# A change to a kernel

A Trainium2 kernel in Tile. Each change is traced through the code before it is run; then its result is given, and at the end why.

## The inputs

From the reference program:

~~~python
D_MODEL = 1024
BATCH = 1
SEQ = 256
DEPTH = 1
MEM_LEN = 256
MOBA_HEADS = 8
MOBA_HEAD_DIM = 64
MOBA_BLOCK = 256
MOBA_TOPK = 3
FOX_HEADS = 8
FOX_HEAD_DIM = 64
MEM_HEADS = 4
MEM_HEAD_DIM = 128
Q_BLOCK = 128
ROPE_THETA = 500000.0
ROPE_FRACTION_DIV = 4
N_BRANCHES = 3
D_FF = ((-((-8 * D_MODEL) // 3)) + 255) // 256 * 256
NORM_EPS = 1e-6
MOBA_WIDTH = MOBA_HEADS * MOBA_HEAD_DIM
FOX_WIDTH = FOX_HEADS * FOX_HEAD_DIM
MEM_WIDTH = MEM_HEADS * MEM_HEAD_DIM
IN_SIZES = (MOBA_WIDTH,) * 3 + (FOX_WIDTH,) * 3 + (FOX_HEADS, MEM_WIDTH) + (D_MODEL,) * N_BRANCHES
D_IN = sum(IN_SIZES)
DEPTH_2 = 2
N_MIXERS = 4
N_HEADS = 8
HEAD_DIM = D_MODEL // N_HEADS
ROPE_THETA_2 = 10000.0
HG_CHUNK = 64
DA_HALF = HEAD_DIM // 2
NSA_GROUPS = 2
NSA_HPG = N_HEADS // NSA_GROUPS
CMP_BLOCK = 32
CMP_STRIDE = 16
SLC_BLOCK = 64
SLC_TOPK = 16
WINDOW = 512
NSA_Q_BLOCK = 64
D_FF_2 = 2816
N_EXPERTS = 8
TOP_K = 2
D_FF_EXPERT = 3584
MOE_BLOCK = 128
LN_EPS = 1e-5
NEG = -1e30
FORCE = 1e9
def setup_inputs(seed=0):
    out = dict(first_inputs(seed))
    for name, value in second_inputs(seed + 1).items():
        if name != "x":
            out[name + "_2"] = value
    return out
def setup_inputs(seed=0):
    import zlib
    import numpy as np
    out = dict(_drawn_inputs(seed))
    spreads = {}
    factors = {'g_q_moba': 3.436,
     'g_k_moba': 3.294,
     'g_q_fox': 2.888,
     'g_k_fox': 3.195,
     'g_q_mem': 7.426,
     'g_k_mem': 5.38,
     'g_mem': 3.672,
     'hg_lb_2': 8.0,
     'hg_norm_g_2': 8.0,
     'da_norm_g_2': 8.0}
    for name, (base, spread) in spreads.items():
        noise = np.random.default_rng([zlib.crc32(name.encode()), seed]).standard_normal(out[name].shape)
        drawn = base * np.exp(spread * noise) if base else spread * noise
        out[name] = jnp.asarray(drawn.astype(out[name].dtype))
    for name, factor in factors.items():
        out[name] = (out[name] * factor).astype(out[name].dtype)
    return out
~~~

## The kernel

This version passes the check below. Parts that the changes do not touch are left out, as marked.

~~~python
import math
from contextlib import ExitStack
import numpy as np
import concourse.bass as bass
import concourse.tile as tile
from concourse import mybir
from concourse._compat import with_exitstack
F32 = mybir.dt.float32
F32R = mybir.dt.float32r
BF16 = mybir.dt.bfloat16
U32 = mybir.dt.uint32
I32 = mybir.dt.int32
AF = mybir.ActivationFunctionType
ALU = mybir.AluOpType
AX = mybir.AxisListType
PSUM = bass.MemoryType.PSUM
D = 1024
S = 256
KD = D // 128
DFF = 2816
NE = 8
DFE = 3584
NCH = DFE // 512
NEG = -1e30
LAM_INIT = 0.8 - 0.6 * math.exp(-0.3 * 1)
ALPHA = 4.0 ** 0.25
MS = {mybir.EngineType.Activation, mybir.EngineType.DVE}
LOGEXP = "natural_log_exp_and_others"
C_ID, C_ONES, C_BLK, C_MISC, C_KEEP = 0, 128, 256, 384, 416
C_F1, C_RM, C_COSM, C_SINM, C_CAUS, C_F1E = 416, 416, 544, 800, 1056, 1184
C_HM, C_HME = 1184, 1824
C_DA, C_RD, C_COSD, C_SIND, C_DAE = 1824, 1824, 1952, 2208, 2464
C_RT, C_STRI, C_IOTA, C_N = 2464, 2464, 2592, 2720
P_QM, P_KM, P_QF, P_KF, P_QC, P_KC, P_HN, P_DN, P_BF, P_LAM, P_LB, P_N = 0, 1, 2, 3, 4, 5, 6, 7, 8, 9, 13, 37
def constants():
# ... lines 36 to 62 left out
    c[:, C_CAUS:C_CAUS + 128] = np.where(p[None, :] <= p[:, None], 0.0, NEG)
    for i, b in enumerate((32, 16, 8, 4, 2)):
        same = p[:, None] // b == p[None, :] // b
        c[:, C_HM + 128 * i:C_HM + 128 * (i + 1)] = (
# ... lines 67 to 93 left out
    def cols8(w, c0, n):
        out.extend((w, None, 0, 8, c, 256) for c in range(c0, c0 + n, 256))
    def cols4(w, c0, n, rows=D):
        out.extend((w, None, k, 4, c, 512) for c in range(c0, c0 + n, 512) for k in range(0, rows, 512))
    def rows2(w, r0=0, n=D):
        out.extend((w, None, k, 2, 0, D) for k in range(r0, r0 + n, 256))
    def ffn(g, u, d):
        for f in range(0, DFF, 256):
            cols8(g, f, 256)
            cols8(u, f, 256)
            if f:
                rows2(d, f - 256, 256)
        rows2(d, DFF - 256, 256)
# ... lines 107 to 135 left out
    for e in range(NE):
        for c in range(NCH + 1):
            if c < NCH:
                out.extend((w, e, k, 4, c * 512, 512) for w in ("moe_w_gate_2", "moe_w_up_2") for k in (0, 512))
            if c:
                out.extend(("moe_w_down_2", e, (c - 1) * 512 + r, 2, 0, D) for r in (0, 256))
    return out, first
class Stream:
    def __init__(self, nc, src, kinds, raw, hi, lo):
        self.nc, self.src, self.kinds = nc, src, kinds
        self.rings = {"r": list(raw), "h": list(hi), "l": list(lo)}
        self.turn = {"r": 0, "h": 0, "l": 0}
        self.loaded, self.parts = {}, {}
        self.seek(0)
    def seek(self, i):
        self.n_load = self.n_split = self.n_use = i
    def grow(self, kind, more):
        self.turn[kind] = len(self.rings[kind])
        self.rings[kind] = self.rings[kind] + list(more)
    def _tile(self, kind, dtype):
        ring = self.rings[kind]
        p = ring[self.turn[kind] % len(ring)]
        self.turn[kind] += 1
        return p.tile([128, 2048], dtype, tag="w" + kind, name="w" + kind, bufs=ring.count(p))
    def load(self, n):
        while self.n_load < n:
            t = self._tile("r", F32)
            self.nc.sync.dma_start(out=t, in_=self.src[self.n_load])
            self.loaded[self.n_load] = t
            self.n_load += 1
    def _split(self):
        self.load(min(len(self.kinds), self.n_split + 1 + len(self.rings["r"])))
        t = self.loaded.pop(self.n_split)
        h, l = self._tile("h", F32R), self._tile("l", F32R)
        self.nc.scalar.activation(out=h, in_=t, func=AF.Copy)
        self.nc.vector.tensor_tensor(l, t, h.bitcast(F32), op=ALU.subtract)
        self.parts[self.n_split] = (h, l)
        self.n_split += 1
    def ahead(self, n):
        while self.n_split < min(len(self.kinds), self.n_use + n):
            self._split()
    def get(self, ahead=None):
        self.ahead(len(self.rings["h"]) if ahead is None else ahead + 1)
        k = self.kinds[self.n_use][3]
        h, l = self.parts.pop(self.n_use)
        self.n_use += 1
        return (h.rearrange("p (k c) -> p k c", k=k), l.rearrange("p (k c) -> p k c", k=k))
@with_exitstack
def tile_kernel(ctx: ExitStack, tc: tile.TileContext, cst, par, wst, x, mem, g_mix, g_mem, g_ffn, w_forget,
                moe_w_router, ln_g, ln_b, out, dbg=None):
    nc = tc.nc
    V, A, T = nc.vector, nc.scalar, nc.tensor
    kinds, first_expert = plan()
    pool = lambda name, bufs=1, **k: ctx.enter_context(tc.tile_pool(name=name, bufs=bufs, **k))
    const = pool("const")
    wp = pool("wp")
    W = Stream(nc, wst, kinds, [wp] * 2, [wp] * 4, [wp] * 4)
    sm = pool("sm", 2)
    mo = pool("router")
    act = pool("act", 2)
    psA = pool("psA", 4, space=PSUM)
    psB = pool("psB", 4, space=PSUM)
    def pa(name="pa"):
        return psA.tile([128, 512], F32, tag="A", name=name)
    def pb(name="pb"):
        return psB.tile([128, 512], F32, tag="B", name=name)
    def half(ps):
        return ps.rearrange("p (b t) -> p b t", b=2)
    def dump(name, ap):
        if dbg is not None and name in dbg:
            nc.sync.dma_start(out=dbg[name], in_=ap)
            return dbg.get("stop") == name
    c1 = ctx.enter_context(ExitStack())
    f1 = c1.enter_context(tc.tile_pool(name="f1", bufs=1))
    cs = const.tile([128, C_KEEP], F32, name="cs")
    pr = const.tile([128, P_N], F32, name="pr")
    res = const.tile([128, 2, D], F32, name="res")
    identb = const.tile([128, 128], BF16, name="identb")
    causb = const.tile([128, 128], BF16, name="causb")
    cf = f1.tile([128, C_F1E - C_F1], F32, name="cf")
    memt = f1.tile([128, 2, D], F32, tag="mg", name="memt")
    wf = f1.tile([128, KD, 8], F32, name="wf")
    def bcast(row):
        t = sm.tile([128, D], F32, tag="gb", name="gb", bufs=2)
        nc.sync.dma_start(out=t, in_=row.partition_broadcast(128))
        return t
    A.preload_act_table_set(LOGEXP)
    nc.sync.dma_start(out=memt[:, 0], in_=mem[0:128, :])
    gb_mem = bcast(g_mem)
    nc.sync.dma_start(out=cs, in_=cst[:, 0:C_KEEP])
    nc.sync.dma_start(out=memt[:, 1], in_=mem[128:256, :])
    ident = cs[:, C_ID:C_ID + 128]
    ones = cs[:, C_ONES:C_ONES + 128]
    blk = cs[:, C_BLK:C_BLK + 128]
    eps6 = cs[:, C_MISC + 18:C_MISC + 19]
    eps5 = cs[:, C_MISC + 19:C_MISC + 20]
    def logexp_after(ins):
        with tc.issue_after(ins.ins):
            A.preload_act_table_set(LOGEXP)
    def rstd_small(ms, scale, eps):
        v, r, w = (sm.tile([128, 1], F32, tag=n, name=n, bufs=4) for n in ("nv", "nr", "nw"))
        V.tensor_scalar(out=v, in0=ms, scalar1=scale, scalar2=eps, op0=ALU.mult, op1=ALU.add)
        A.activation(out=r, in_=v, func=AF.Ln)
        A.activation(out=r, in_=r, func=AF.Exp, scale=-0.5)
        V.scalar_tensor_tensor(out=w, in0=v, scalar=r, in1=r, op0=ALU.mult, op1=ALU.mult)
        V.tensor_scalar(out=w, in0=w, scalar1=-0.5, scalar2=1.5, op0=ALU.mult, op1=ALU.add)
        V.tensor_tensor(w, w, r, op=ALU.mult)
        return w
    def evac_split(hi, lo, ps):
        A.activation(out=hi, in_=ps, func=AF.Copy)
        V.tensor_tensor(lo, ps, hi.bitcast(F32), op=ALU.subtract)
    def new_x():
        return (act.tile([128, KD, S], F32R, tag="xh", name="xh"), act.tile([128, KD, S], F32R, tag="xl", name="xl"))
    def to_fm(X, src, t, c, bank):
        ps = bank("tp").rearrange("p (k c) -> p k c", k=4)
        for k in range(4):
            T.transpose(ps[:, k], src[:, k * 128:k * 128 + 128], ident)
        r, tk = slice(4 * c, 4 * c + 4), slice(t * 128, t * 128 + 128)
        evac_split(X[0][:, r, tk], X[1][:, r, tk], ps)
    def mm3(ps, pairs, first=True, last=True, late=1):
        n = len(pairs)
        for i, ((ah, al), (bh, bl)) in enumerate(pairs):
            T.matmul(ps, ah, bh, start=first and i == 0, stop=False)
            if late:
                T.matmul(ps, al, bh, start=False, stop=False)
            else:
                T.matmul(ps, ah, bl, start=False, stop=False)
        for i, ((ah, al), (bh, bl)) in enumerate(pairs):
            if late:
                T.matmul(ps, ah, bl, start=False, stop=last and i == n - 1)
            else:
                T.matmul(ps, al, bh, start=False, stop=last and i == n - 1)
    def rms_t(X, src, gb, t, bank, sp):
        st = sm.tile([128, 1], F32, tag="rst", name="rst")
        n = sp.tile([128, D], F32, tag="th", name="nrm", bufs=1)
        A.activation(out=n, in_=src[:, t], func=AF.Square, accum_out=st)
        st = rstd_small(st, 1.0 / D, 1e-6)
        for c in range(2):
            cc = slice(c * 512, c * 512 + 512)
            V.scalar_tensor_tensor(out=n[:, cc], in0=src[:, t, cc], scalar=st, in1=gb[:, cc], op0=ALU.mult,
                                   op1=ALU.mult)
        for c in range(2):
            cc = slice(c * 512, c * 512 + 512)
            to_fm(X, n[:, cc], t, c, bank)
    def fm_unit(X, nk=8, cols=256):
        wh, wl = W.get()
        outs = []
        for c2 in range(0, cols, 256):
            ps = half(pa("fm"))
            for b in range(2):
                c = slice(c2 + b * 128, c2 + b * 128 + 128)
                mm3(ps[:, b], [((wh[:, k, c], wl[:, k, c]), (X[0][:, k], X[1][:, k])) for k in range(nk)],
                    late=0)
            outs.append(ps)
        return outs
    def tok_cols(X, ahead=None):
        w = [W.get(ahead), W.get(ahead)]
        for t in range(2):
            tk = slice(t * 128, t * 128 + 128)
            ps = pa("tk")
            mm3(ps, [((X[0][:, k, tk], X[1][:, k, tk]), (w[k // 4][0][:, k % 4], w[k // 4][1][:, k % 4]))
                     for k in range(KD)])
            yield t, ps
    def rows_acc(y, w, accs, t, first, last):
        tk = slice(t * 128, t * 128 + 128)
        for c in range(2):
            cc = slice(c * 512, c * 512 + 512)
            mm3(accs[2 * t + c], [((y[0][:, k, tk], y[1][:, k, tk]), (w[0][:, k, cc], w[1][:, k, cc]))
                                  for k in range(2)], first, last)
    def blocks2(Y, u):
        return Y[0][:, 2 * u:2 * u + 2], Y[1][:, 2 * u:2 * u + 2]
    def out_proj(Y, accs, after=None):
        for u in range(2):
            w = W.get()
            for t in range(2):
                rows_acc(blocks2(Y, u), w, accs, t, u == 0, False)
            if after is not None:
                after(u)
        w = [W.get(), W.get(2)]
        def tail(t):
            for u in (2, 3):
                rows_acc(blocks2(Y, u), w[u - 2], accs, t, False, u == 3)
        return tail
    def joined(tail, finish, start, between=None):
        with tc.manual_schedule(engines=MS):
            tail(0)
            finish(0)
# ... lines 323 to 332 left out
    def ffn_begin(X, ff):
        U = (ff.tile([128, 2, S], F32R, tag="uh", name="uh"), ff.tile([128, 2, S], F32R, tag="ul", name="ul"))
        w = []
        def start(t):
# ... lines 337 to 343 left out
            def rest():
                sg = ff.tile([128, 2, S], F32, tag="sg", name="sg")
                A.activation(out=sg[:, 0], in_=ps[:, 0], func=AF.Silu)
                V.tensor_tensor(sg[:, 0], sg[:, 0], ps[:, 1], op=ALU.mult)
                tp = pb("tp").rearrange("p (k c) -> p k c", k=4)
                for k in range(2):
                    T.transpose(tp[:, k], sg[:, 0, k * 128:k * 128 + 128], ident)
                evac_split(U[0][:, :, tk], U[1][:, :, tk], tp[:, 0:2])
            return rest
        return start, U
    def ffn(X, U, accs, ff):
        prev = U
        for f in range(256, DFF, 256):
            U = (ff.tile([128, 2, S], F32R, tag="uh", name="uh"), ff.tile([128, 2, S], F32R, tag="ul", name="ul"))
            (pg,) = fm_unit(X)
            sg = ff.tile([128, 2, S], F32, tag="sg", name="sg")
            last_silu = A.activation(out=sg, in_=pg, func=AF.Silu)
            (pu,) = fm_unit(X)
            V.tensor_tensor(sg, sg, pu, op=ALU.mult)
            evac_split(U[0], U[1], sg)
            if f < DFF - 256:
                w = W.get()
                for t in range(2):
                    rows_acc(prev, w, accs, t, f == 256, False)
                prev = U
        logexp_after(last_silu)
        w = [W.get(), W.get(2)]
        def tail(t):
            for y, wd, e in ((prev, w[0], False), (U, w[1], True)):
                rows_acc(y, wd, accs, t, False, e)
        return tail
    Xm, X = new_x(), new_x()
    vc = f1.tile([128, 2, 512], F32, name="v", tag="v", bufs=2)
    W.load(2)
    nc.sync.dma_start(out=res[:, 0], in_=x[0:128, :])
    gb_mix = bcast(g_mix)
    nc.sync.dma_start(out=res[:, 1], in_=x[128:256, :])
    W.load(4)
    nc.sync.dma_start(out=pr, in_=par)
    nc.sync.dma_start(out=cf, in_=cst[:, C_F1:C_F1E])
    nc.sync.dma_start(out=wf, in_=w_forget)
    tok = tok_cols(Xm)
    for t in range(2):
        rms_t(Xm, memt, gb_mem, t, pa, f1)
        A.activation(out=vc[:, t], in_=next(tok)[1], func=AF.Copy)
    V.tensor_copy(identb, ident)
    V.tensor_copy(causb, cf[:, C_CAUS - C_F1:C_CAUS - C_F1 + 128])
    gq = f1.tile([128, 6], F32, name="gq")
    for c, s, n in ((P_QM, 0.125, 64), (P_KM, 1.0, 64), (P_QF, 0.125, 64), (P_KF, 1.0, 64),
                    (P_QC, 128.0 ** -0.5, 128), (P_KC, 1.0, 128)):
        V.tensor_scalar(out=gq[:, c:c + 1], in0=pr[:, c:c + 1], scalar1=-s / (2 * n), scalar2=None, op0=ALU.mult)
    wfh = f1.tile([128, KD, 16], F32R, name="wfh")
    wfl = f1.tile([128, KD, 16], F32R, name="wfl")
    for j in range(2):
        evac_split(wfh[:, :, 8 * j:8 * j + 8], wfl[:, :, 8 * j:8 * j + 8], wf)
    def rope_fm(sp, d, s, tab, rm, co, si):
        rp = half(pb("rp"))
        T.matmul(rp, tab[:, 0:128], s, start=True, stop=True)
        tmp = sm.tile([128, 2, S], F32, tag="sq", name="rt", bufs=2)
        cb = tab[:, co - rm:co - rm + S][:, None, :].to_broadcast([128, 2, S])
        sb = tab[:, si - rm:si - rm + S][:, None, :].to_broadcast([128, 2, S])
        V.tensor_tensor(tmp, rp, sb, op=ALU.mult)
        V.tensor_tensor(d, s, cb, op=ALU.mult)
        V.tensor_tensor(d, d, tmp, op=ALU.add)
    def inv_rms(src, ones_m, n, eps, handle=False):
        sq = sm.tile([128, 2, S], F32, tag="sq", name="sq", bufs=2)
        A.activation(out=sq, in_=src, func=AF.Square)
        ms = half(pb("ms"))
        T.matmul(ms, ones_m, sq, start=True, stop=True)
        A.activation(out=sq, in_=ms, func=AF.Ln, scale=1.0 / n, bias=eps)
        A.activation(out=sq, in_=sq, func=AF.Exp, scale=-0.5)
        r2 = sm.tile([128, 2, S], F32, tag="r2", name="r2", bufs=1)
        last = A.activation(out=r2, in_=sq, func=AF.Square)
        V.scalar_tensor_tensor(out=r2, in0=ms, scalar=n * (1e-6 if eps is eps6 else 1e-5), in1=r2, op0=ALU.add,
                               op1=ALU.mult)
        V.scalar_tensor_tensor(out=sq, in0=r2, scalar=3.0 * n, in1=sq, op0=ALU.subtract, op1=ALU.mult)
        return (sq, last) if handle else sq
    def qk_norm(X, gcol, ones_m, n, name, rope, between=None):
        dst = f1.tile([128, 4, S], F32, name=name, tag="qk", bufs=4)
        for u in range(2):
            (ps,) = fm_unit(X)
            rs = inv_rms(ps, ones_m, n, eps6)
            d = dst[:, 2 * u:2 * u + 2]
            V.scalar_tensor_tensor(out=d, in0=ps, scalar=gq[:, gcol:gcol + 1], in1=rs, op0=ALU.mult, op1=ALU.mult)
            if rope:
                rope_fm(f1, d, d, cf, C_RM, C_COSM, C_SINM)
            if between is not None:
                between(u)
        return dst
    def val(X):
        v = f1.tile([128, 2, 512], F32, name="v", tag="v", bufs=2)
        for t, ps in tok_cols(X):
            A.activation(out=v[:, t], in_=ps, func=AF.Copy)
        return v
    latest = {}
    def scores(sp, q, k, causal, bias=None, bufs=3):
        n0 = 128 if causal else S
        ps = pb("sc")[:, 0:n0 + S]
        P = sp.tile([128, 512], F32, name="P", tag="P", bufs=bufs)[:, 0:n0 + S]
        nmx = sm.tile([128, 2], F32, tag="nmx", name="nmx", bufs=4)
        sums = sm.tile([128, 2], F32, tag="sums", name="sums", bufs=4)
# ... lines 445 to 456 left out
    def attention(Y, nh, dh, q, k, v, causal, bias=None):
# ... lines 458 to 460 left out
        for h in range(nh):
            P, rs = scores(f1, q(h), k(h), causal, bias(h) if bias is not None else None)
            for t, c in ((0, slice(0, n0)), (1, slice(n0, n0 + S))):
                V.tensor_scalar(out=P[:, c], in0=P[:, c], scalar1=rs[:, t:t + 1], scalar2=None, op0=ALU.mult)
# ... lines 465 to 474 left out
            pt = f1.tile([128, 4, 128], F32, tag="pt", name="pt", bufs=2)
# ... lines 476 to 486 left out
    def pair(t):
        return lambda h: t[64 * (h % 2):64 * (h % 2) + 64, h // 2]
    rms_t(X, res, gb_mix, 0, pa, f1)
    kc = qk_norm(Xm, P_KC, ones, 128, "kc", False, lambda u: u or rms_t(X, res, gb_mix, 1, pa, f1))
    qc = qk_norm(X, P_QC, ones, 128, "qc", False)
    yc = attention(new_x(), 4, 128, lambda h: qc[:, h], lambda h: kc[:, h], vc, False)
# ... lines 493 to 498 left out
    ym = attention((f1.tile([128, 4, S], F32R, name="yh"), f1.tile([128, 4, S], F32R, name="yl")), 8, 64, pair(qm), pair(km), vm, True)
    dump("ymh", ym[0].bitcast(F32))
    mg = f1.tile([128, KD, S], F32, name="mg", tag="mg")
    def branch(Y, first=False):
        th = f1.tile([128, KD, S], F32, name="th", tag="th", bufs=1)
        for u in range(4):
            (ps,) = fm_unit(X)
            A.activation(out=th[:, 2 * u:2 * u + 2], in_=ps, func=AF.Copy)
        logexp_after(A.activation(out=th, in_=th, func=AF.Sigmoid))
        for u in range(2):
            for j, ps in enumerate(fm_unit(Y, nk=4, cols=512)):
                sl = slice(4 * u + 2 * j, 4 * u + 2 * j + 2)
                if first:
                    V.tensor_tensor(mg[:, sl], th[:, sl], ps, op=ALU.mult)
                else:
                    V.tensor_tensor(th[:, sl], th[:, sl], ps, op=ALU.mult)
                    V.tensor_tensor(mg[:, sl], mg[:, sl], th[:, sl], op=ALU.add)
# ... lines 516 to 520 left out
    fx = f1.tile([16, S], F32, name="fx")
    fa = f1.tile([16, S], F32, name="fa")
    cum = f1.tile([16, S], F32, name="cum")
    V.tensor_scalar(out=fx, in0=fp, scalar1=pr[0:16, P_BF:P_BF + 1], scalar2=None, op0=ALU.add)
    A.activation(out=fa, in_=fx, func=AF.Abs)
    A.activation(out=fa, in_=fa, func=AF.Exp, scale=-1.0)
    A.activation(out=fa, in_=fa, func=AF.Ln, bias=1.0)
# ... lines 528 to 530 left out
    def fox_bias(h):
        m = C_MISC
        fq = f1.tile([16, S], F32, name="fq", tag="fq", bufs=1)
        fk = f1.tile([16, S], F32, name="fk", tag="fk", bufs=1)
        V.tensor_scalar(out=fq, in0=cum, scalar1=cs[0:16, m:m + 1], scalar2=cs[0:16, m + 2 + h:m + 3 + h],
                        op0=ALU.mult, op1=ALU.add)
        V.tensor_scalar(out=fk, in0=cum, scalar1=cs[0:16, m + 1:m + 2], scalar2=cs[0:16, m + 10 + h:m + 11 + h],
                        op0=ALU.mult, op1=ALU.add)
        return fq, fk
    vf = val(X)
    yf = attention(new_x(), 8, 64, pair(qf), pair(kf), vf, True, fox_bias)
    dump("yfh", yf[0][:, 0:4].bitcast(F32))
    branch(ym)
    branch(yf)
    gb_ffn = bcast(g_ffn)
    Y = new_x()
    for u in range(4):
        y = blocks2(Y, u)
        evac_split(y[0], y[1], mg[:, 2 * u:2 * u + 2])
    c1.close()
    c2 = ctx.enter_context(ExitStack())
    ff = c2.enter_context(tc.tile_pool(name="f2", bufs=2, reuse_waits="tile"))
    accs = [pb("acc") for _ in range(4)]
    tail = out_proj(Y, accs)
    X = new_x()
    start, U = ffn_begin(X, ff)
    def add_res(accs, t, c):
        cc = slice(c * 512, c * 512 + 512)
        V.tensor_tensor(res[:, t, cc], accs[2 * t + c], res[:, t, cc], op=ALU.add)
        return res[:, t, cc]
    def finish(t):
        for c in range(2):
            add_res(accs, t, c)
        rms_t(X, res, gb_ffn, t, pa, ff)
    joined(tail, finish, start)
    if dump("x1", res):
        return
    wr = mo.tile([128, KD, 8], F32, name="wrt")
    nc.sync.dma_start(out=wr, in_=moe_w_router)
    ct = mo.tile([128, C_N - C_RT], F32, name="ct")
    nc.sync.dma_start(out=ct, in_=cst[:, C_RT:C_N])
    stri = ct[:, C_STRI - C_RT:C_STRI - C_RT + 128]
    iota = ct[:, C_IOTA - C_RT:C_IOTA - C_RT + 128]
    iota8 = cs[:, C_MISC + 20:C_MISC + 28]
    R = mo.tile([128, KD, 16], F32R, name="wrh")
    evac_split(R[:, :, 0:8], R[:, :, 8:16], wr)
    acc2 = [pb("acc") for _ in range(4)]
    tail = ffn(X, U, acc2, ff)
    X2 = new_x()
    def finish(t):
        for c in range(2):
            to_fm(X2, add_res(acc2, t, c), t, c, pa)
    def norm_t(src, gb, bb, t, st, after):
        mv = sm.tile([128, 2], F32, tag="bmv", name="bmv")
        V.bn_aggr(out=mv, in_=st)
        r = rstd_small(mv[:, 1:2], 1.0, 1e-5)
        half_row = [src[:, t, c * 512:c * 512 + 512] for c in range(2)]
        for c, d in enumerate(half_row):
            V.scalar_tensor_tensor(out=d, in0=d, scalar=mv[:, 0:1], in1=gb[:, c * 512:c * 512 + 512],
                                   op0=ALU.subtract, op1=ALU.mult)
        for c, d in enumerate(half_row):
            V.scalar_tensor_tensor(out=d, in0=d, scalar=r, in1=bb[:, c * 512:c * 512 + 512], op0=ALU.mult,
                                   op1=ALU.add)
        for c, d in enumerate(half_row):
            after(d, t, c)
    def ln_t(X, accs, gb, bb, bank, t):
        st = sm.tile([128, 2, 6], F32, tag="bst", name="bst")
        for c in range(2):
            cc = slice(c * 512, c * 512 + 512)
            V.scalar_tensor_tensor(out=res[:, t, cc], in0=res[:, t, cc], scalar=ALPHA, in1=accs[2 * t + c],
                                   op0=ALU.mult, op1=ALU.add)
            V.bn_stats(out=st[:, c], in_=res[:, t, cc])
        norm_t(res, gb, bb, t, st, lambda d, t, c: to_fm(X, d, t, c, bank))
    def norm_rows(d, o, gcol):
        rs, last = inv_rms(o, ones, 128, eps5, True)
        d = rs if d is None else d
        V.scalar_tensor_tensor(out=d, in0=o, scalar=gcol, in1=rs, op0=ALU.mult, op1=ALU.mult)
        return d, last
    def val8(v, X, c, ahead=None):
        tok = tok_cols(X, ahead)
        def start(t):
            ps = next(tok)[1]
            return lambda: A.activation(out=v[:, t, c * 512:c * 512 + 512], in_=ps, func=AF.Copy)
        return start
    ch = ctx.enter_context(ExitStack())
    hpl = []
    def open_hp():
        c2.close()
        hpl.append(ch.enter_context(tc.tile_pool(name="hp", bufs=1, reuse_waits="tile")))
        hpl.append(hpl[0].tile([128, 2, D], F32, name="v8"))
        hpl.append(val8(hpl[1], X2, 0, 0))
    joined(tail, finish, lambda t: hpl[2](t), open_hp)
    X, (hp, v, _) = X2, hpl
    if dump("x2", res):
        return
    gb, bb = bcast(ln_g[0, 0]), bcast(ln_b[0, 0])
    hc = hp.tile([128, C_HME - C_HM], F32, name="hcs")
    nc.sync.dma_start(out=hc, in_=cst[:, C_HM:C_HME])
    lbr = pr[:, P_LB:P_LB + 24].rearrange("p (r h) -> p r h", r=3)
    le = hp.tile([128, 3, 8], F32, name="le")
    lb = hp.tile([128, 8], F32, name="lb")
    om = hp.tile([128, 8], F32, name="om")
    V.tensor_tensor(lb, lbr[:, 0], lbr[:, 1], op=ALU.max)
    V.tensor_tensor(lb, lb, lbr[:, 2], op=ALU.max)
    V.tensor_tensor(le, lbr, lb[:, None, :].to_broadcast([128, 3, 8]), op=ALU.subtract)
    A.activation(out=le, in_=le, func=AF.Exp)
    V.tensor_tensor(lb, le[:, 0], le[:, 1], op=ALU.add)
    V.tensor_tensor(lb, lb, le[:, 2], op=ALU.add)
    V.reciprocal(out=lb, in_=lb)
    V.tensor_tensor(lb, lb, le[:, 0], op=ALU.mult)
    V.tensor_scalar(out=om, in0=lb, scalar1=-1.0, scalar2=1.0, op0=ALU.mult, op1=ALU.add)
    gh = hp.tile([128, 1], F32, name="gh")
    V.tensor_scalar(out=gh, in0=pr[:, P_HN:P_HN + 1], scalar1=-1.0 / 256, scalar2=None, op0=ALU.mult)
    def query_forget(hf):
        q, k, F = (hp.tile([128, 4, S], F32, name=n, tag=n, bufs=2) for n in ("hq", "hk", "hf"))
# ... lines 646 to 660 left out
    def decayed_scores(q, k, F):
        s0 = hp.tile([128, 4, S], F32, name="s0", tag="s0", bufs=2)
        s1 = hp.tile([128, 4, 128], F32, name="s1", tag="s1", bufs=2)
        sq = (s0[:, :, 0:128], s1)
        def square(a, b, st, tt):
            ps = pb("lv").rearrange("p (h t) -> p h t", h=4)
            for h in range(4):
                T.matmul(ps[:, h], a[:, h, st * 128:st * 128 + 128], b[:, h, tt * 128:tt * 128 + 128],
                         start=True, stop=True)
            return ps
        for st in range(2):
            V.tensor_tensor(sq[st], square(k, q, st, st), ident[:, None, :].to_broadcast([128, 4, 128]),
                            op=ALU.mult)
        Q = hp.tile([128, 4, S], F32, name="hQ", tag="hQ", bufs=2)
        V.tensor_tensor(Q, q, F, op=ALU.mult)
        dec, b, i = F, 1, 4
        while b < S:
# ... lines 678 to 680 left out
            for st in range(2):
                ps = square(k, Q, st, st)
                if 2 * b >= 64:
                    for r in range(0, 128, 2 * b):
                        A.activation(out=sq[st][r:r + b, :, r + b:r + 2 * b], in_=ps[r:r + b, :, r + b:r + 2 * b],
                                     func=AF.Copy)
                else:
                    mk = hc[:, 128 * i:128 * i + 128].bitcast(U32)
                    V.copy_predicated(out=sq[st], mask=mk[:, None, :].to_broadcast([128, 4, 128]), data=ps)
            n = 4 * S // (2 * b)
            vw = lambda t: t.rearrange("p h (n e b) -> p (h n) e b", e=2, b=b)
# ... lines 692 to 694 left out
            nd = hp.tile([128, 4, S // (2 * b)], F32, name="nd", tag=f"nd{b}", bufs=1)
# ... lines 696 to 704 left out
    o = hp.tile([128, KD, S], F32, name="o")
# ... lines 706 to 712 left out
            T.matmul(op[:, b, 128:256], v[:, 1, hv], s1[:, h % 4], start=False, stop=True)
        normed = norm_rows(o[:, 2 * u:2 * u + 2], op, gh)[1]
    Y = new_x()
    for u in range(4):
        (ps,) = fm_unit(X)
        g = sm.tile([128, 2, S], F32, name="g", tag="sq", bufs=2)
        with tc.issue_after(normed.ins):
            last = A.activation(out=g, in_=ps, func=AF.Sigmoid)
        V.tensor_tensor(g, g, o[:, 2 * u:2 * u + 2], op=ALU.mult)
        y = blocks2(Y, u)
        evac_split(y[0], y[1], g)
    logexp_after(last)
    ch.close()
    c3 = ctx.enter_context(ExitStack())
    wx = pool("wx", side="right", reuse_waits="tile")
    ff = c3.enter_context(tc.tile_pool(name="f3", bufs=2, reuse_waits="tile"))
    acc3 = [pa("acc") for _ in range(4)]
    tail = out_proj(Y, acc3)
    X3 = new_x()
    start, U = ffn_begin(X3, ff)
    joined(tail, lambda t: ln_t(X3, acc3, gb, bb, pb, t), start)
    W.grow("r", [wx] * 3)
    if dump("h00", res):
        return
    gb2, bb2 = bcast(ln_g[0, 1]), bcast(ln_b[0, 1])
    acc4 = [pb("acc") for _ in range(4)]
    tail = ffn(X3, U, acc4, ff)
    X4 = new_x()
    cd_ = ctx.enter_context(ExitStack())
    dpl = []
    def open_da():
        c3.close()
        dpl.append(cd_.enter_context(tc.tile_pool(name="da", bufs=1, reuse_waits="tile")))
        dpl.append(dpl[0].tile([128, 2, D], F32, name="v8"))
        dpl.append(val8(dpl[1], X4, 0, 0))
    joined(tail, lambda t: ln_t(X4, acc4, gb2, bb2, pa, t), lambda t: dpl[2](t), open_da)
    X, (dp, v, _) = X4, dpl
    if dump("h01", res):
        return
    gb, bb = bcast(ln_g[1, 0]), bcast(ln_b[1, 0])
    if True:
        ca = ctx.enter_context(ExitStack())
        AT = dp.tile([128, 8, 384], F32, name="AT")
        nl = dp.tile([128, 1], F32, name="nl")
        gd = dp.tile([128, 1], F32, name="gd")
        da = ca.enter_context(tc.tile_pool(name="da2", bufs=1))
        cd = da.tile([128, C_DAE - C_DA], F32, name="cd")
        nc.sync.dma_start(out=cd, in_=cst[:, C_DA:C_DAE])
        lam = da.tile([64, 2], F32, name="lam")
        for j in range(2):
            V.tensor_tensor(lam[:, j:j + 1], pr[0:64, P_LAM + 2 * j:P_LAM + 2 * j + 1],
                            pr[0:64, P_LAM + 2 * j + 1:P_LAM + 2 * j + 2], op=ALU.mult)
        lp = pb("lp")[:, 0:2]
        T.matmul(lp, cs[0:64, C_ONES:C_ONES + 128], lam, start=True, stop=True)
        le2 = da.tile([128, 2], F32, name="le2")
        A.activation(out=le2, in_=lp, func=AF.Exp)
# ... lines 769 to 771 left out
        def roped(sc):
            (ps,) = fm_unit(X)
            s = da.tile([128, 2, S], F32, name="ds", tag="ds", bufs=2)
            A.activation(out=s, in_=ps, func=AF.Copy, scale=sc)
            d = da.tile([128, 2, S], F32, name="dq", tag="dq", bufs=4)
            rope_fm(da, d, s, cd, C_RD, C_COSD, C_SIND)
            return d
        Y = new_x()
        def av(u):
            op = half(pb("ov"))
            for b in range(2):
                h = 2 * u + b
                hv = slice(h * 128, h * 128 + 128)
                T.matmul(op[:, b], v[:, 0, hv], AT[:, h, 0:256], start=True, stop=False)
                T.matmul(op[:, b, 128:256], v[:, 1, hv], AT[:, h, 256:384], start=False, stop=True)
            nr = norm_rows(None, op, gd)[0]
            y = blocks2(Y, u)
            evac_split(y[0], y[1], nr)
# ... lines 790 to 811 left out
                av(1)
        h5 = latest["scores"]
        head(*qk, 6)
        h6 = latest["scores"]
        head(*qk, 7)
        h7 = latest["scores"]
        start = val8(v, X, 1)
        with tc.issue_after(h4.ins):
            start(0)()
        with tc.issue_after(h5.ins):
            start(1)()
        av(2)
        av(3)
        acc5 = [pa("acc") for _ in range(4)]
        with tc.issue_after(h7.ins):
            tail = out_proj(Y, acc5)
        ca.close()
        wx2 = pool("wx2", side="right", reuse_waits="tile")
        W.grow("r", [wx2] * 3)
    cd_.close()
    mp = pool("moe", reuse_waits="tile")
    X5 = new_x()
    lg, m8, M0, M, G, rk = (mo.tile([128, 2, 8], F32, name=n) for n in ("lg", "m8", "M0", "M", "G", "rk"))
    i8 = mo.tile([128, 2, 8], U32, name="i8")
    fi = mo.tile([128, 2, 2], F32, name="fi")
    gt = mo.tile([128, 2, 2], F32, name="gt")
    def logits(t):
        tk = slice(t * 128, t * 128 + 128)
        lp = pb("lgp")
        for k in range(KD):
            T.matmul(lp[:, 0:16], X5[0][:, k, tk], R[:, k], start=k == 0, stop=False)
            T.matmul(lp[:, 0:8], X5[1][:, k, tk], R[:, k, 0:8], start=False, stop=k == KD - 1)
        return lp
    def route(t, lp):
        V.tensor_copy(lg[:, t], lp[:, 0:8])
        V.tensor_tensor(lg[:, t], lg[:, t], lp[:, 8:16], op=ALU.add)
        V.max(out=m8[:, t], in_=lg[:, t])
        V.max_index(out=i8[:, t], in_max=m8[:, t], in_values=lg[:, t])
        V.tensor_copy(fi[:, t], i8[:, t, 0:2])
        V.tensor_scalar(out=M0[:, t], in0=iota8, scalar1=fi[:, t, 0:1], scalar2=None, op0=ALU.is_equal)
        V.scalar_tensor_tensor(out=M[:, t], in0=iota8, scalar=fi[:, t, 1:2], in1=M0[:, t], op0=ALU.is_equal,
                               op1=ALU.add)
    def ranks():
        rp = pb("rkp")[:, 0:16].rearrange("p (t e) -> p t e", t=2)
        T.matmul(rp[:, 0], stri, M[:, 0], start=True, stop=True)
        T.matmul(rp[:, 1], ones, M[:, 0], start=True, stop=False)
        T.matmul(rp[:, 1], stri, M[:, 1], start=False, stop=True)
        V.scalar_tensor_tensor(out=rk, in0=rp, scalar=1.0, in1=M, op0=ALU.add, op1=ALU.mult)
        V.tensor_scalar(out=rk, in0=rk, scalar1=-1.0, scalar2=None, op0=ALU.add)
    def dense(t, w):
        tk = slice(t * 128, t * 128 + 128)
        ps = pa("gu")
        mm3(ps, [((X5[0][:, k, tk], X5[1][:, k, tk]), (w[k // 4][0][:, k % 4], w[k // 4][1][:, k % 4]))
                 for k in range(KD)])
        return ps
    def silu(ps):
        sg = mp.tile([128, 512], F32, name="sg", tag="sg", bufs=2)
        A.activation(out=sg, in_=ps, func=AF.Silu)
        return sg
    def slots(e, base):
        Pm = mp.tile([128, 2, 128], F32, name="Pm", tag="Pm", bufs=2)
        r = rk[:, :, e]
        if base:
            r = mp.tile([128, 2], F32, name="rb", tag="rb", bufs=2)
            V.tensor_scalar(out=r, in0=rk[:, :, e], scalar1=float(-base), scalar2=None, op0=ALU.add)
        for t in range(2):
            V.tensor_scalar(out=Pm[:, t], in0=iota, scalar1=r[:, t:t + 1], scalar2=None, op0=ALU.is_equal)
        return Pm
    def gather(Pm):
        x2 = act.tile([128, 2, KD, 128], F32R, name="xe", tag="xh")
        xe = (x2[:, 0], x2[:, 1])
        for k4 in range(0, KD, 4):
            ps = pb("gx").rearrange("p (k c) -> p k c", k=4)
            for k in range(4):
                for t in range(2):
                    T.matmul(ps[:, k], res[:, t, (k4 + k) * 128:(k4 + k + 1) * 128], Pm[:, t], start=t == 0,
                             stop=t == 1)
            evac_split(xe[0][:, k4:k4 + 4], xe[1][:, k4:k4 + 4], ps)
        return xe
    def back(Pm, e):
        pT = pb("pT").rearrange("p (c t) -> p c t", c=4)
        for t in range(2):
            T.transpose(pT[:, t], Pm[:, t], ident)
        gp = pT[:, 2, 0:1]
        for t in range(2):
            T.matmul(gp, Pm[:, t], G[:, t, e:e + 1], start=t == 0, stop=t == 1)
        PT = mp.tile([128, 2, 128], F32R, name="PT", tag="PT", bufs=2)
        gs = mp.tile([128, 1], F32, name="gs", tag="gs", bufs=2)
        A.activation(out=PT, in_=pT[:, 0:2], func=AF.Copy)
        V.tensor_copy(gs, gp)
        return PT, gs
    macc = act.tile([128, 2, D], F32, name="macc", tag="xl")
    yy = act.tile([128, 2, D], F32R, name="yy", tag="xl")
    cmax = mo.tile([128, 1], F32, name="cmax")
    cint = mo.tile([128, 1], I32, name="cint")
    def gates():
        for t in range(2):
            V.tensor_tensor(gt[:, t, 1:2], m8[:, t, 1:2], m8[:, t, 0:1], op=ALU.subtract)
            A.activation(out=gt[:, t, 1:2], in_=gt[:, t, 1:2], func=AF.Exp)
            V.tensor_scalar(out=gt[:, t, 0:1], in0=gt[:, t, 1:2], scalar1=1.0, scalar2=None, op0=ALU.add)
            V.reciprocal(out=gt[:, t, 0:1], in_=gt[:, t, 0:1])
            V.tensor_tensor(gt[:, t, 1:2], gt[:, t, 1:2], gt[:, t, 0:1], op=ALU.mult)
            V.tensor_tensor(G[:, t], M[:, t], M0[:, t], op=ALU.subtract)
            V.tensor_scalar(out=G[:, t], in0=G[:, t], scalar1=gt[:, t, 1:2], scalar2=None, op0=ALU.mult)
            V.scalar_tensor_tensor(out=G[:, t], in0=M0[:, t], scalar=gt[:, t, 0:1], in1=G[:, t], op0=ALU.mult,
                                   op1=ALU.add)
        cp = pb("cp")[:, 0:8]
        for t in range(2):
            T.matmul(cp, ones, M[:, t], start=t == 0, stop=t == 1)
        V.tensor_reduce(out=cmax, in_=cp, axis=AX.X, op=ALU.max)
        V.tensor_copy(cint, cmax)
        V.tensor_scalar(out=macc, in0=res, scalar1=ALPHA, scalar2=None, op0=ALU.mult)
    def expert(sl, e, nxt, late, begun=None):
        Pm, xe = sl
        accs = ret = prev = turn = None
        def features(turn):
            U = (mp.tile([128, 4, 128], F32R, name="uh", tag="uh", bufs=2),
                 mp.tile([128, 4, 128], F32R, name="ul", tag="ul", bufs=2))
            pT = pb("uT").rearrange("p (c t) -> p c t", c=4)
            for j in range(4):
                if len(turn) == 1:
                    T.transpose(pT[:, j], turn[0][:, j * 128:j * 128 + 128], ident)
                else:
                    for t in range(2):
                        T.matmul(pT[:, j], turn[t][:, j * 128:j * 128 + 128], Pm[:, t], start=t == 0, stop=t == 1)
            evac_split(U[0], U[1], pT)
            return U
        for c in range(NCH + 1):
            if c == 0 and begun is not None:
                turn = begun
            elif c < NCH:
                for g in range(2):
                    ps = pa("gu")
                    for u in range(2):
                        w = W.get()
                        mm3(ps, [((xe[0][:, 4 * u + k], xe[1][:, 4 * u + k]), (w[0][:, k], w[1][:, k]))
                                 for k in range(4)], u == 0, u == 1)
                        if c and g + u == 0:
                            prev = features(turn)
                    if g == 0:
                        sg = mp.tile([128, 512], F32, name="sg", tag="sg", bufs=2)
                        A.activation(out=sg, in_=ps, func=AF.Silu)
                    else:
                        V.tensor_tensor(sg, sg, ps, op=ALU.mult)
                turn = [sg]
            else:
                prev = features(turn)
            if c == 0:
                if late is not None:
                    late()
                accs = [pb("dn") for _ in range(2)]
            if c == 2 and begun is not None:
                gates()
            if c == 4 and nxt is not None:
                ret = nxt()
            if c == 5:
                PT, gs = back(Pm, e)
            if c:
                for u in range(2):
                    w = W.get()
                    for n in range(2):
                        cc = slice(n * 512, n * 512 + 512)
                        mm3(accs[n], [((prev[0][:, 2 * u + k], prev[1][:, 2 * u + k]), (w[0][:, k, cc], w[1][:, k, cc]))
                                      for k in range(2)], c == 1 and u == 0, c == NCH and u == 1)
        y = (yy[:, 0], yy[:, 1])
        for n in range(2):
            cc = slice(n * 512, n * 512 + 512)
            A.activation(out=y[0][:, cc], in_=accs[n], func=AF.Copy, scale=gs)
            V.scalar_tensor_tensor(out=y[1][:, cc], in0=accs[n], scalar=gs, in1=y[0][:, cc].bitcast(F32),
                                   op0=ALU.mult, op1=ALU.subtract)
        def scatter():
            for t in range(2):
                for n in range(2):
                    cc = slice(n * 512, n * 512 + 512)
                    ps = pb("sp")
                    T.matmul(ps, PT[:, t], y[0][:, cc], start=True, stop=False)
                    T.matmul(ps, PT[:, t], y[1][:, cc], start=False, stop=True)
                    V.tensor_tensor(macc[:, t, cc], macc[:, t, cc], ps, op=ALU.add)
        return ret, scatter
    def at(e, base):
        Pm = slots(e, base)
        return Pm, gather(Pm)
    def experts(sl, base, begun=None):
        late = None
        for e in range(NE):
            sl, late = expert(sl, e, (lambda e=e: at(e + 1, base)) if e + 1 < NE else None, late,
                              None if e else begun)
        late()
    gbf, bbf = bcast(ln_g[1, 1]), bcast(ln_b[1, 1])
    with tc.manual_schedule(engines=MS):
        tail(0)
        ln_t(X5, acc5, gb, bb, pb, 0)
        tail(1)
        lp0 = logits(0)
        wg = [W.get(0), W.get(0)]
        g0 = dense(0, wg)
        wu = [W.get(0), W.get(0)]
        u0 = dense(0, wu)
        ln_t(X5, acc5, gb, bb, pb, 1)
        lp1 = logits(1)
        route(0, lp0)
        g1 = dense(1, wg)
        route(1, lp1)
        ranks()
        Pm = slots(0, 0)
        s0 = silu(g0)
        V.tensor_tensor(s0, s0, u0, op=ALU.mult)
        u1 = dense(1, wu)
        s1 = silu(g1)
        W.ahead(2)
        xe = gather(Pm)
        V.tensor_tensor(s1, s1, u1, op=ALU.mult)
        experts((Pm, xe), 0, [s0, s1])
    most = nc.values_load(cint[0:1, 0:1], min_val=0, max_val=S)
    with tc.If(most > 128):
        W.seek(first_expert)
        experts(at(0, 128), 128)
    for t in range(2):
        st = sm.tile([128, 2, 6], F32, tag="bst", name="bst")
        for c in range(2):
            V.bn_stats(out=st[:, c], in_=macc[:, t, c * 512:c * 512 + 512])
        norm_t(macc, gbf, bbf, t, st, lambda d, t, c: nc.sync.dma_start(
            out=out[t * 128:t * 128 + 128, c * 512:c * 512 + 512], in_=d))
def arrange(inputs):
    i = {k: np.asarray(v) for k, v in inputs.items()}
    kinds, _ = plan()
    wst = np.empty((len(kinds), 128, 2048), np.float32)
    for n, (name, e, r, k, c, cols) in enumerate(kinds):
        w = i[name]
        w = w if w.ndim == 2 else w[0] if e is None else w[0, e]
        wst[n] = w[r:r + 128 * k, c:c + cols].reshape(k, 128, cols).transpose(1, 0, 2).reshape(128, 2048)
    def rows(w):
        return np.ascontiguousarray(w.reshape(KD, 128, -1).transpose(1, 0, 2))
    a = {"cst": constants(), "par": params(i), "wst": wst, "x": i["x"][0], "mem": i["mem"][0], "g_mix": i["g_mix"][0],
         "g_mem": i["g_mem"][0], "g_ffn": i["g_ffn"][0], "w_forget": rows(i["w_in"][0][:, 3072:3080]),
         "moe_w_router": rows(i["moe_w_router_2"][0]), "ln_g": i["ln_g_2"], "ln_b": i["ln_b_2"]}
    return {f"in_{k}_dram": np.ascontiguousarray(v) for k, v in a.items()}
def kernel(**inputs):
    import concourse.bacc as _bacc
    from concourse.bass_utils import run_bass_kernel_spmd as _run
    nc = _bacc.Bacc("TRN2", target_bir_lowering=False, num_devices=1)
    arrays = arrange(inputs)
    args = [nc.dram_tensor(n, a.shape, mybir.dt.from_np(a.dtype), kind="ExternalInput").ap()
            for n, a in arrays.items()]
    args.append(nc.dram_tensor("out_0_dram", (S, D), F32, kind="ExternalOutput").ap())
    with tile.TileContext(nc) as tc:
        tile_kernel(tc, *args)
    r = _run(nc, [arrays], core_ids=[0])
    return r.results[0]["out_0_dram"].reshape(1, S, D)
~~~

## The check

Each version is built for the chip and then run in the instruction-level simulator with its race detector on. The run must end, and the outputs must be finite and agree with the reference within bounds. A version can fail by a data race, a semaphore race, a deadlock, NaN or inf, wrong values, a read of memory that it has not written, or a refusal by the build. The simulator fills memory that was never written with NaN and refuses most reads of bytes that still belong to an earlier tile. Tile gives a tile its slot at its first write; tiles of one tag take their slots in the order in which the code first writes them, while other ready work may be reordered; a deadlock over slots is found when the kernel is built.

## Change 1, to the kernel above

~~~diff
--- before.py
+++ after.py
@@ -189,7 +189,7 @@
     pool = lambda name, bufs=1, **k: ctx.enter_context(tc.tile_pool(name=name, bufs=bufs, **k))
     const = pool("const")
     wp = pool("wp")
-    W = Stream(nc, wst, kinds, [wp] * 2, [wp] * 4, [wp] * 4)
+    W = Stream(nc, wst, kinds, [wp] * 2, [wp] * 4, [wp] * 3)
     sm = pool("sm", 2)
     mo = pool("router")
     act = pool("act", 2)
@@ -823,11 +823,11 @@
         av(2)
         av(3)
         acc5 = [pa("acc") for _ in range(4)]
-        with tc.issue_after(h7.ins):
+        with tc.issue_after(h6.ins):
             tail = out_proj(Y, acc5)
         ca.close()
         wx2 = pool("wx2", side="right", reuse_waits="tile")
-        W.grow("r", [wx2] * 3)
+        W.grow("r", [wx2] * 4)
     cd_.close()
     mp = pool("moe", reuse_waits="tile")
     X5 = new_x()
~~~

### Trace

1. Hunks.
- Hunk 1: the ring of low weight parts, tag "wl" in `wp`, drops from 4 to 3 slots of [128, 2048] float32r, 8 KiB per partition each. Tag "wh" keeps 4.
- Hunk 2a: the NoSync edge of `out_proj(Y, acc5)` moves from `h7` to `h6`.
- Hunk 2b: the raw ring gains 4 "wr" tiles in `wx2` instead of 3, 8 KiB more per partition.

2. How far does the split run ahead? `get` calls `self.ahead(len(self.rings["h"]) if ahead is None else ahead + 1)`, and `ahead` splits while `n_split < n_use + n`. The depth comes from ring "h", still 4. A default `get` of unit n has therefore traced splits up to n+3, each writing one `h` on ScalarE and one `l` on VectorE. `bufs=ring.count(p)` gives "wl" 3 slots, so, as long as the low parts are read and released in the order of their units, the write of l(j) needs l(j-3) released, that is, all matmuls reading it finished.

3. First trips: `tok_cols(Xm)` does `w = [W.get(ahead), W.get(ahead)]` with `ahead=None`. The first get splits 0 to 3, the second splits 4. l0, l1, l2 take the three slots. l3 waits for l0, and l4 for l1. Their readers are the `mm3` of t=0 and t=1, traced later and needing `rms_t(Xm, ...)` on VectorE. Is that a cycle? No `manual_schedule` surrounds these lines, and other ready work may be reordered past the blocked write. The `rms_t` ops read `memt` and `gb_mem`, not l3. The unchanged version has this same shape with h4 and l4 waiting on unit 0, and h4 still does. The two matmul groups finish, and l3 and l4 follow.

4. Middle trip: `fm_unit` uses one unit n. l(n+3) waits on l(n), whose matmuls need X and a bank of tag "A". Those depend on evacuations of earlier units only, so the wait resolves by reordering. In the tails, `w = [W.get(), W.get(2)]` holds l(n) and l(n+1). The first get splits to n+3, and the second asks for n+1+3 = n+4 exclusive, adding nothing. l(n+3) now waits on `tail(1)` reading l(n). It was traced before `joined` opens its `manual_schedule`, and its order against the block's VectorE work is not fixed by a printed line. The rest of `joined` (323 to 332) and `start` are left out, so this place stays open.

5. The printed manual block before the experts holds more. Let the tail of `out_proj(Y, acc5)` hold units n and n+1. Then `wg = [W.get(0), W.get(0)]` takes n+2 and n+3, both already split. `wu = [W.get(0), W.get(0)]` takes n+4 and n+5, and with `ahead(1)` each is split at its own get. After `tail(1)`, l(n) and l(n+1) are free. With 3 slots, l(n+3) takes the slot of l(n), l(n+4) takes that of l(n+1), and l(n+5) needs l(n+2), which is `wg[0][1]`.

6. Who reads `wg[0][1]` last? `g1 = dense(1, wg)`, through `T.matmul(ps, ah, bl, ...)` in `mm3`, for k = 0 to 3. `g1` also reads `X5[0][:, k, tk]` for t=1, which is written by `evac_split` inside `ln_t(X5, acc5, gb, bb, pb, 1)`. That comes after the VectorE chain `scalar_tensor_tensor`, `bn_stats`, `bn_aggr` and the normalising ops. In the code the order is `wu` (split of n+5), `u0`, `ln_t(..., 1)`, then `g1`. Four low tiles (wg twice, wu twice) are meant to be live together, which matches the old count of 4 exactly.

7. Can VectorE run `ln_t(..., 1)` ahead of the blocked `tensor_tensor(l, t, ...)` for n+5? The block is `tc.manual_schedule(engines=MS)`, and `MS` holds Activation and DVE. The Trainium skill does not say what that call does. By its name and argument it keeps the written order on those two engines. The Trainium skill, page "PSUM — Partial Sum Buffer", states that the VectorE queue is strict FIFO. In that order the write of l(n+5) waits for `g1`, `g1` waits for the X5 t=1 data, and that data waits for VectorE ops queued behind the write of l(n+5). The cycle is closed. Later in the block, default gets in `expert` split n+3 while l(n) is unread, which adds further candidates.

8. Hunk 2a only loosens an ordering edge. Data dependences on `Y`, the weights and `acc5` remain tracked, and `av(3)` still needs the scores of head 7. It adds no hazard. The way `latest["scores"]` is set is left out.

9. Hunk 2b: `wx2` grows from 24 to 32 KiB while `wp` shrinks by 8 KiB, a net change of zero. `grow` sets `turn` to the old length, and `bufs=ring.count(p)` is 4 for `wx2`. The ring has 9 entries, so `_split` loads up to 10 ahead, and each load waits only for the split nine units earlier.

10. Weighing: the slot cycle of steps 5 to 7 holds on every schedule if the manual order binds VectorE. A similar cycle in `joined` could come earlier and would be the same class of fault. Space is unchanged, and no unwritten read appears. A deadlock over slots is found when the kernel is built, so the forecast is a deadlock reported there. The remaining doubt is the exact meaning of `manual_schedule`.

Verdict before the run: it deadlocks (chance of passing: 5 in 100).

### Result

The version deadlocked.

~~~text
DeadlockException: Deadlock detected!
Tile gb_9000 (needed by I-9001, InstDMACopy from kernel.py::220) is waiting for a slot of tag 'gb' (without tag= or offset=, a tile's tag is its name) of pool 'sm' (bufs=2); all of that tag's slots are held by gb_7941, gb_7943.
Tile wr_9349 (needed by I-9350, InstDMACopy from kernel.py::163) is waiting for a slot of tag 'wr' (without tag= or offset=, a tile's tag is its name) of pool 'wx2' (bufs=4); all of that tag's slots are held by wr_9130, wr_9132, wr_9134, wr_9136.
Tile wr_9138 (needed by I-9139, InstDMACopy from kernel.py::163) is waiting for a slot of tag 'wr' (without tag= or offset=, a tile's tag is its name) of pool 'wp' (bufs=2); all of that tag's slots are held by wr_8941, wr_8971.
Tile wl_9147 (needed by I-9149, InstTensorTensor from kernel.py::171) is waiting for a slot of tag 'wl' (without tag= or offset=, a tile's tag is its name) of pool 'wp' (bufs=3); all of that tag's slots are held by wl_8944, wl_8974, wl_9141.
Tile wr_9310 (needed by I-9311, InstDMACopy from kernel.py::163) is waiting for a slot of tag 'wr' (without tag= or offset=, a tile's tag is its name) of pool 'wx' (bufs=3); all of that tag's slots are held by wr_8813, wr_8911, wr_9304.
If the tiles on a line above must be live at the same time, raise bufs= for their tag or give some of them another tag.
  line 1057, in kernel: with tile.TileContext(nc) as tc:
~~~

## Trying a fix

Steps 5 to 7 found it: wl_9147 is the low part of `wu[1]`, while wl_8944, wl_8974 and wl_9141 are those of `wg[0]`, `wg[1]` and `wu[0]`. Reading `wg` out before `wu` is fetched keeps three slots sufficient; the gb and wr lines are followers.

~~~diff
--- before.py
+++ after.py
@@ -1006,10 +1006,10 @@
         wg = [W.get(0), W.get(0)]
         g0 = dense(0, wg)
-        wu = [W.get(0), W.get(0)]
-        u0 = dense(0, wu)
         ln_t(X5, acc5, gb, bb, pb, 1)
         lp1 = logits(1)
         route(0, lp0)
         g1 = dense(1, wg)
+        wu = [W.get(0), W.get(0)]
+        u0 = dense(0, wu)
         route(1, lp1)
         ranks()
~~~

The `wu` splits now follow `ln_t(..., 1)` and `g1` in written order, so the blocked write waits only for work in front of it. `W.ahead(2)` follows `u1`, and each default get in `expert` waits for matmuls whose inputs are already written. Four "A" banks still hold `g0`, `g1`, `u0`, `u1`, and space is unchanged. The remaining risk is a later slot or space fault hidden so far by this deadlock. Chance of passing: 83 in 100.

The patched version passed the check.

The pass bears out the cycle of steps 5 to 7, and the patch cures it: three low slots suffice once `g1` is written before `wu` is fetched. All lines of the change stay, and it was not run on a chip. Given up is the chance for `u0` to overlap `ln_t(X5, acc5, gb, bb, pb, 1)`. The moved edge to `h6` and the fourth `wx2` tile passed together with the rest. No other printed place needs mending.

## Why change 1 failed

The message asks for as many slots as there are tiles that must be live at the same time. That the four low tiles must be so here comes from the code: the last reader of the oldest needs work written after the blocked write on VectorE. That `manual_schedule(engines=MS)` holds VectorE to the written order is inferred from the code and the two results. Before the change, the fourth slot of `[wp] * 4` took the low part of unit n+5, which protected these lines.

On a chip. The build stops while the instructions are being ordered, so no program exists and nothing reaches a chip.

The trace in hindsight. The forecast was right. Steps 5 to 7 decided it. Step 7 rested on a guess about `manual_schedule`, which both results support. Step 4 rested on left-out lines of `joined`; the build got past them, so no earlier cycle arose. The further candidates in `expert` that step 7 names are no cycles: the patched version runs them with three slots and passes.

Step 9 is false twice. "loads up to 10 ahead": the bound is exclusive, so nine ahead. "waits only for the split nine units earlier": `grow` resets `turn`, so the load of n+13 (likely wr_9138) waits for the split of n+7, six earlier.

To carry over. When a ring of tile slots shrinks, count the tiles of that tag held together at each place where several are fetched and reused, above all inside a manually ordered block. Check whether the last reader of the oldest tile needs work written after the blocked write on the same engine.
